# Hybrid S5 and LRU trunk with gated feed-forward and adaptive modulation

A Trainium2 kernel in Tile, and a series of changes to it. Each change is traced through the code, then its result is given.

The kernel runs an S5 mixing layer with a GLU, a feed-forward layer, an LRU layer and a second feed-forward layer on activations held in SBUF as `X` and, split into high and low F32R parts, as `H`. `Stream` walks one list of items: each item is loaded by DMA into one of four `raw` slots; `w` items are split into `wh` and `wl` pieces of up to eight blocks, four pieces at a time, while `p`, `a` and `q` items compute columns of the modulation vector `modr`. `next()`, `take()`, `used()` and `free()` hand pieces to TensorE and give them back, and `ahead()` steps further items until it meets a `q`, or a `w` while four pieces are live. Matmuls accumulate in PSUM banks, which ScalarE and VectorE copy out. Tile adds the semaphores and assigns slots, under a manual schedule.

## The inputs

The reference program's inputs, by name, type and shape:

~~~text
x: float32 [1, 256, 2048]
c: float32 [1, 2048]
norm_g: float32 [2, 2, 2048]
w_ada: float32 [2, 2048, 12288]
b_ada: float32 [2, 12288]
s5_w_in: float32 [1, 2048, 2048]
s5_lam_re: float32 [1, 128, 64]
s5_lam_im: float32 [1, 128, 64]
s5_log_dt: float32 [1, 128]
s5_b_re: float32 [1, 128, 64, 16]
s5_b_im: float32 [1, 128, 64, 16]
s5_c_re: float32 [1, 128, 16, 64]
s5_c_im: float32 [1, 128, 16, 64]
s5_d: float32 [1, 2048]
s5_w_glu: float32 [1, 2048, 4096]
lru_w_in: float32 [1, 2048, 5632]
lru_conv_w: float32 [1, 4, 1, 2816]
lru_conv_b: float32 [1, 2816]
lru_w_rg: float32 [1, 16, 176, 176]
lru_b_rg: float32 [1, 2816]
lru_w_ig: float32 [1, 16, 176, 176]
lru_b_ig: float32 [1, 2816]
lru_lam: float32 [1, 2816]
lru_w_out: float32 [1, 2816, 2048]
ffn_w_gu: float32 [2, 2048, 11264]
ffn_w_down: float32 [2, 5632, 2048]
final_g: float32 [2048]
~~~

## The kernel

This version passes the check below. Parts that the changes do not touch are left out, as marked.

~~~python
import math
from contextlib import ExitStack
import numpy as np
import concourse.bass as bass
import concourse.tile as tile
from concourse import mybir
from concourse._compat import with_exitstack
from concourse.masks import make_identity
F32 = mybir.dt.float32
F32R = mybir.dt.float32r
I32 = mybir.dt.int32
AF = mybir.ActivationFunctionType
ALU = mybir.AluOpType
ADD, SUB, MUL = ALU.add, ALU.subtract, ALU.mult
PSUM = bass.MemoryType.PSUM
P = 128
T = 256
MAGIC = 12582912.0
LOG2E = 1.4426950408889634
LN2_HI = 0.693359375
LN2_LO = -2.12194440e-4
TWO_PI_A = 6.28125
TWO_PI_B = 0.0019350051879882812
TWO_PI_C = 2.0 * math.pi - TWO_PI_A - TWO_PI_B
PI_LIM = 3.1415925
def bc(ap, axis, n):
    ap = ap.unsqueeze(axis)
    shape = list(ap.shape)
    shape[axis] = n
    return ap.to_broadcast(shape)
# ... lines 31 to 54 left out
class S5:
    def __init__(self, nc, const, gen, ps, lam, bcd, ident):
        self.nc, self.const, self.gen, self.ps = nc, const, gen, ps
        self.lam, self.bcd, self.ident = lam, bcd, ident
        self.work = None
        self.gt = {}
        self.bct = {}
    def load(self):
        self.lam_t = self.const.tile([P, 4, 64], F32, name="s5lam")
        self.nc.sync.dma_start(self.lam_t, self.lam)
    def load_bc(self, t):
        if t < 16:
            bct = self.gen.tile([P, 4, 4, 16], F32, tag="bct", bufs=2, name=f"bct{t}")
            self.nc.sync.dma_start(bct, self.bcd[t])
            self.bct[t] = bct
    def prep(self, w):
        nc, c = self.nc, self.const
        v, s = nc.vector, nc.scalar
        N = 64
        lr, li, ldt, self.dsk = (self.lam_t[:, i] for i in range(4))
        self.ag = c.tile([P, 2, N, 4], F32, name="s5ag")
        self.al = c.tile([P, 3, N, 5], F32, name="s5al")
        self.dec = c.tile([P, N], F32, name="s5dec")
        self.ph = c.tile([P, 2, 2, N, 8], F32, name="s5ph")
        self.gs = c.tile([P, 2, 4, 4, 32], F32, name="s5gs")
        self.ls = [c.tile([P, 2, 4, 5, 32], F32, name=f"s5ls{i}") for i in range(4)]
        self.d0 = [c.tile([P, 4, 64], F32, name=f"s5d0{i}") for i in range(2)]
        self.pT = self.ps.tile([P, 4, 4, 32], F32, tag="pt", bufs=1, name="s5pT")
# ... lines 83 to 87 left out
        def one(nm):
            return w.tile([P, N], F32, tag=nm, name=nm)
        def two(nm):
            return w.tile([P, 2, N], F32, tag=nm, name=nm)
        mm = w.tile([P, 2, N, 4], F32, name="prm")
        nn = w.tile([P, 2, N, 4], F32, name="prn")
# ... lines 94 to 97 left out
            def wide(x):
                if not k:
                    return bc(x, 1, 2)
                return bc(x, 2, k)
# ... lines 102 to 110 left out
        def normalise(a):
            m = mm[:, :, :, 0]
            v.tensor_tensor(m, a, a, MUL)
            v.tensor_tensor(m[:, 0], m[:, 0], m[:, 1], ADD)
            v.tensor_scalar(m[:, 0], m[:, 0], -0.5, 1.5, MUL, ADD)
            v.tensor_tensor(a, a, bc(m[:, 0], 1, 2), MUL)
# ... lines 117 to 195 left out
    def gen_gl(self, t):
# ... lines 197 to 202 left out
        B = [bct[:, i] for i in range(2)]
        C = [bct[:, 2 + i] for i in range(2)]
        m = [g.tile([P, 4, 5, 16], F32, tag=f"gm{i}", bufs=1, name=f"gm{i}_{t}") for i in range(2)]
        def prod(out, a, pw, n):
            e.tensor_tensor(out[:, :, 0:n], bc(a, 2, n), bc(pw, 3, 16), MUL)
# ... lines 208 to 222 left out
    def gen_p(self, t):
# ... lines 224 to 227 left out
        pt = g.tile([P, 2, 4, 8, 8], F32, tag="pt", bufs=2, name=f"pt{t}")
        lo = [bc(self.ph[:, i, 0, sl], 2, 8) for i in range(2)]
        hi = [bc(self.ph[:, i, 1, sl], 3, 8) for i in range(2)]
        for i, e in ((0, nc.gpsimd), (1, nc.vector if self.work else nc.gpsimd)):
            if e is nc.gpsimd:
                pm = [g.tile([P, 4, 8, 8], F32, tag=f"pm{j}", bufs=1, name=f"pm{i}{j}_{t}") for j in range(2)]
            else:
                pm = self.work.tile([P, 2, 4, 8, 8], F32, tag="sm", bufs=1, name=f"pm{i}_{t}")
# ... lines 236 to 242 left out
    def gen2(self, t):
# ... lines 244 to 248 left out
        def tr(i):
            if i == 0:
                d["G"] = g.tile([P, 2, 4, 128], F32, tag="G", bufs=2, name=f"G{t}")
            pg = self.ps.tile([P, 4, 128], F32, tag="pg", bufs=1, name=f"pg{t}_{i}")
            for r in range(4):
                nc.tensor.transpose(pg[:, r], gs[:, i, r], self.ident)
            nc.scalar.activation(d["G"][:, i], pg, AF.Copy)
        def tt(r, i):
            for q in range(4):
                nc.tensor.matmul(pt[32 * q:32 * q + 32, r, q:4], gs[:, i, r, 3], ls[:, i, r, 0:4 - q],
                                 start=(i == 0), stop=(i == 1), tile_position=(0, 32 * q), skip_group_check=True)
        def ev():
            d["T"] = g.tile([P, 4, 4, 32], F32, tag="T", bufs=3, name=f"T{t}")
            for r in range(4):
                nc.vector.scalar_tensor_tensor(d["T"][:, r], self.ident.rearrange("p (q c) -> p q c", c=32),
                                               self.dsk[:, 4 * t + r:4 * t + r + 1], pt[:, r], MUL, ADD)
# ... lines 265 to 267 left out
    def u2(self, t, u):
        nc = self.nc
        U = self.work.tile([P, 4, 64], F32, tag="U2", bufs=2, name=f"U2_{t}")
        for r in range(4):
            for q in range(4):
                nc.scalar.activation(U[32 * q:32 * q + 32, r], u[32 * r:32 * r + 32, 64 * q:64 * q + 64], AF.Copy)
        self.gt[t]["U"] = U
    def states(self, t):
# ... lines 276 to 280 left out
        G, U = d["G"], d["U"]
        st = {}
        def mm(i, rr):
            if i == 0 and rr == 0:
                st["pv"] = self.ps.tile([P, 2, 4, 64], F32, tag="pv", bufs=1, name=f"pv{t}")
            for r in (rr, rr + 1):
                nc.tensor.matmul(st["pv"][:, i, r], G[:, i, r], U[:, r], start=True, stop=True)
        def chain():
# ... lines 289 to 291 left out
            def wt(nm):
                return w.tile([P, 2, T], F32, tag=nm, bufs=1, name=f"{nm}_{t}")
# ... lines 294 to 300 left out
            S = w.tile([P, 2, 4, 64], F32, tag="S", bufs=1, name=f"S_{t}")
# ... lines 302 to 308 left out
    def outs(self, t, done):
# ... lines 310 to 315 left out
        def rnd(q, j):
            U, S, Tt = d["U"], d["S"], d["T"]
            if q == 0 and j == 0:
                st["py"] = self.ps.tile([P, 4, 64], F32, tag="py", bufs=1, name=f"py{t}")
# ... lines 320 to 329 left out
        def fin():
            del self.gt[t]
            done(t, st["py"].rearrange("p a b -> p (a b)"))
        return [lambda q=q: (rnd(q, 0), rnd(q, 1), rnd(q, 2)) for q in range(4)] + [fin]
class Stream:
    def __init__(self, nc, raw, spl, items, nraw, npiece, cond, condz, ones, raw_mod):
        self.nc, self.raw, self.spl = nc, raw, spl
        self.items, self.nraw, self.npiece = items, nraw, npiece
# ... lines 338 to 348 left out
    def load(self, upto):
        while self.loaded < min(upto, len(self.items)):
            kind, ap, n = self.items[self.loaded]
            t = self.raw.tile([P, 2048], F32, tag="raw", name=f"raw{self.loaded}")
            nk = n if kind == "w" else 16
            self.nc.sync.dma_start(t[:, 0:nk * P], ap)
            self.tiles[self.loaded] = t
            self.loaded += 1
    def step(self):
# ... lines 358 to 369 left out
        wh = self.spl.tile([P, 8, P], F32R, tag="wh", name=f"wh{i}_{a}")
        wl = self.spl.tile([P, 8, P], F32R, tag="wl", name=f"wl{i}_{a}")
# ... lines 372 to 382 left out
    def ada_a(self, t, n):
        self.nc.vector.tensor_tensor_reduce(t, t, self.cond, 1.0, 0.0, MUL, ADD, self.mod[:, n:n + 1])
    def ada_p(self, t, n):
        nc = self.nc
        q = n % 4
        if q == 0:
            self.bank = self.ps.tile([P, 512], F32, tag="pa", bufs=1, name=f"pa{n}")
# ... lines 390 to 394 left out
        if q == 3:
            rows = self.ew.tile([P, 512], F32, tag="par", bufs=1, name=f"par{n}")
# ... lines 397 to 399 left out
    def rows_out(self):
        if self.rows:
            nc, (rows, n) = self.nc, self.rows
            pc = self.ps.tile([P, 4], F32, tag="pc", bufs=1, name=f"pc{n}")
            for j in range(4):
                nc.tensor.matmul(pc[:, j:j + 1], rows[:, j * P:j * P + P], self.ones[:, 0:1], start=True, stop=True)
            nc.vector.tensor_copy(self.mod[:, n - 3:n + 1], pc)
            self.rows = None
    def fill(self, n):
        while n and self.done < len(self.items) and self.items[self.done][0] == "q":
            self.step()
            n -= 1
    def upto(self, n):
        while self.done < n:
            self.step()
    def ahead(self, n=1000):
        while n and self.done < len(self.items):
            kind = self.items[self.done][0]
            if kind == "q" or kind == "w" and self.live >= self.npiece:
                return
            self.step()
            n -= 1
    def next(self):
        if not self.pieces:
            self.ahead()
        self.cur = self.pieces.pop(0)
        return self.cur[0], self.cur[1]
    def used(self):
        if self.cur[2]:
            self.live -= 1
            self.ahead()
    def take(self, n):
        while len(self.pieces) < n:
            self.step()
        out, self.pieces = self.pieces[:n], self.pieces[n:]
        return out
    def free(self, n):
        self.live -= n
        self.ahead()
class Model:
    def __init__(self, ctx, tc, d, out):
        self.ctx, self.tc, self.nc, self.d, self.out = ctx, tc, tc.nc, d, out
        self.side = []
    def pump(self, n=1):
        while self.side and n:
            try:
                next(self.side[0])
                n -= 1
            except StopIteration:
                self.side.pop(0)
    def mac(self, bank, w, x, first, last):
        mm = self.nc.tensor.matmul
        wh, wl = w
        if first:
            mm(bank, wh, x, start=True, stop=False, skip_group_check=True)
            mm(bank[:, 0], wl, x[:, 0], start=False, stop=False, skip_group_check=True)
        else:
            mm(bank[:, 0], wl, x[:, 0], start=False, stop=False, skip_group_check=True)
            mm(bank, wh, x, start=False, stop=last, skip_group_check=True)
    def product(self, ps, rhs, nk, name):
        bank = ps.tile([P, 2, T], F32, tag="mm", name=name)
        for k in range(nk):
            self.mac(bank, self.st.next(), rhs(k), k == 0, k == nk - 1)
            self.st.used()
        return bank
    def product2(self, ps, rhs, names):
        banks = [ps.tile([P, 2, T], F32, tag="mm", name=n) for n in names]
        w = self.st.take(32)
        for k in range(16):
            for i in range(2):
                self.mac(banks[i], w[16 * i + k][0:2], rhs(k), k == 0, k == 15)
            if k % 8 == 7:
                self.st.free(2)
        return banks
    def halves(self, pool, bank, dst, name):
        nc = self.nc
        lo = pool.tile([P, T], F32, tag="evlo", bufs=2, name=f"lo_{name}")
        nc.scalar.activation(lo, bank[:, 1], AF.Copy)
        nc.vector.tensor_tensor(dst, bank[:, 0], lo, ADD)
    def split(self, dst, src):
        self.nc.scalar.activation(dst[:, 0], src, AF.Copy)
        self.nc.vector.tensor_tensor(dst[:, 1], src, dst[:, 0].bitcast(F32), SUB)
    def mods(self, layer, which):
        b = layer * 96 + which * 16
        m = self.mod[:, b:b + 16]
        self.nc.vector.tensor_tensor(m, self.modr[:, b:b + 16], self.bada[:, b:b + 16], ADD)
        return m
    def scale(self, layer, which):
        sc = self.mods(layer, 3 * which + 1)
        self.sh = self.mods(layer, 3 * which)
        self.gsc = self.gscs[:, layer, which]
        self.nc.vector.scalar_tensor_tensor(self.gsc, sc, 1.0, self.ng[:, 2 * layer + which], ADD, MUL)
    def sq_add(self, k):
        nc = self.nc
        if k == 0:
            nc.scalar.activation(self.acc, self.X[:, k], AF.Square)
            return
        sq = self.sqp.tile([P, T], F32, tag="sq", bufs=2, name=f"sq{k}")
        nc.scalar.activation(sq, self.X[:, k], AF.Square)
        if k < 15:
            nc.vector.tensor_tensor(self.acc, self.acc, sq, ADD)
        self.sq = sq
    def norm_stat(self, ps, name):
        nc, st = self.nc, self.st
        var = self.ew.tile([P, 2], F32, tag="var", bufs=1, name=f"var_{name}")
        rs = self.ew.tile([P, 2], F32, tag="rs", bufs=1, name=f"rs_{name}")
        banks = [ps.tile([P, 2, T], F32, tag="nrm", bufs=2, name=f"nrm{h}_{name}") for h in range(2)]
        for h in range(2):
            nc.tensor.matmul(banks[h][:, 0, 0:1], self.acc[:, h * P:h * P + P], self.ones[:, 0:1],
                             start=True, stop=False)
        st.ps, st.ew = ps, self.ew
        st.fill(2)
        for h in range(2):
            nc.tensor.matmul(banks[h][:, 0, 0:1], self.sq[:, h * P:h * P + P], self.ones[:, 0:1],
                             start=False, stop=True)
            nc.vector.tensor_scalar(var[:, h:h + 1], banks[h][:, 0, 0:1], 1.0 / 2048.0, 1e-6, MUL, ADD)
        nc.gpsimd.tensor_tensor(rs, var, self.mhalf, ALU.pow)
        st.fill(2)
        st.ahead(1)
        dg = self.ew.tile([P, 2, P], F32, tag="dgn", bufs=1, name=f"dgn_{name}")
        bank = ps.tile([P, 2, T], F32, tag="nrm", bufs=2, name=f"nrb_{name}")
        for h in range(2):
            nc.vector.tensor_scalar(dg[:, h], self.ident, rs[:, h:h + 1], None, MUL)
            nc.tensor.matmul(bank[:, 0, h * P:h * P + P], self.ones, dg[:, h], start=True, stop=True)
        st.ahead(1)
        return bank[:, 0]
    def norm_apply(self, rs, name):
        nc, st = self.nc, self.st
        ts = {}
        def scaled(k):
            ts[k] = self.ew.tile([P, T], F32, tag="nt1", bufs=4, name=f"nt{name}_{k}")
            nc.scalar.activation(ts[k], self.X[:, k], AF.Copy, scale=self.gsc[:, k:k + 1])
        rsb = self.ew.tile([P, T], F32, tag="rsb", bufs=1, name=f"rsb_{name}")
        for k in (1, 3, 5):
            scaled(k)
        nc.scalar.activation(rsb, rs, AF.Copy)
        def norm(k):
            if k >= 16:
                return
            if k % 2:
                nc.gpsimd.tensor_tensor(ts[k], ts[k], rsb, MUL)
            else:
                ts[k] = self.ew.tile([P, T], F32, tag="nt0", bufs=2, name=f"nt{name}_{k}")
                nc.vector.scalar_tensor_tensor(ts[k], self.X[:, k], self.gsc[:, k:k + 1], rs, MUL, MUL)
            nc.scalar.activation(self.H[:, k, 0], ts[k], AF.Identity, bias=self.sh[:, k:k + 1])
        def low(k):
            nc.vector.scalar_tensor_tensor(self.H[:, k, 1], ts[k], self.sh[:, k:k + 1],
                                           self.H[:, k, 0].bitcast(F32), ADD, SUB)
        norm(0)
        norm(1)
        norm(2)
        scaled(7)
        for k in range(0, 16, 2):
            low(k)
            norm(k + 3)
            norm(k + 4)
            low(k + 1)
            if k + 9 < 16:
                scaled(k + 9)
            if k == 2:
                st.rows_out()
    def modulate(self, ps, name):
        self.norm_apply(self.norm_stat(ps, name), name)
    def rhs_h(self, k):
        return self.H[:, k]
    def ffn(self, layer, perm, nxt):
        nc, tc = self.nc, self.tc
        with ExitStack() as c:
            hp = c.enter_context(tc.tile_pool(name=f"ffn{layer}", bufs=1))
            ps = c.enter_context(tc.tile_pool(name=f"ffnps{layer}", bufs=4, space=PSUM))
            self.ew = hp
            self.modulate(ps, f"f{layer}")
            hid = hp.tile([P, 22, 2, T], F32R, name=f"hid{layer}")
            for half in range(2):
                for j in range(22):
                    nm = f"{layer}_{half}_{j}"
                    if j == 0 and half == 0:
                        bg, bu = self.product2(ps, self.rhs_h, [f"g{nm}", f"u{nm}"])
                    else:
                        bg = self.product(ps, self.rhs_h, 16, f"g{nm}")
                        bu = self.product(ps, self.rhs_h, 16, f"u{nm}")
                    g = hp.tile([P, T], F32, tag="g", bufs=2, name=f"gs{nm}")
                    u = hp.tile([P, T], F32, tag="u", bufs=2, name=f"us{nm}")
                    self.halves(hp, bg, g, f"g{nm}")
                    nc.scalar.activation(g, g, AF.Silu)
                    self.halves(hp, bu, u, f"u{nm}")
                    nc.vector.tensor_tensor(u, g, u, MUL)
                    self.split(hid[:, j], u)
                    self.pump()
                if half == 0:
                    g2 = self.mods(layer, 5)
                elif nxt:
                    self.scale(*nxt)
                for m in range(16):
                    nm = f"{layer}_{half}_{m}"
                    bd = self.product(ps, lambda k: hid[:, k], 22, f"d{nm}")
                    x = self.X[:, m]
                    t = hp.tile([P, T], F32, tag="dt", bufs=2, name=f"dt{nm}")
                    gm = g2[:, m:m + 1]
                    nc.vector.scalar_tensor_tensor(t, bd[:, 1], gm, x, MUL, ADD)
                    if perm and half == 1:
                        nc.vector.scalar_tensor_tensor(
                            x.rearrange("p (m q) -> p q m", q=4), bd[:, 0].rearrange("p (q m) -> p q m", q=4), gm,
                            t.rearrange("p (q m) -> p q m", q=4), MUL, ADD)
                    else:
                        nc.vector.scalar_tensor_tensor(x, bd[:, 0], gm, t, MUL, ADD)
                    if half == 1:
                        self.sq_add(m)
                    self.pump()
    def s5_layer(self):
        nc, tc, d = self.nc, self.tc, self.d
        st = self.st
        Y = self.X
        with ExitStack() as c:
            const = c.enter_context(tc.tile_pool(name="s5c", bufs=1))
            gen = c.enter_context(tc.tile_pool(name="s5g", bufs=1))
            s5ps = c.enter_context(tc.tile_pool(name="s5ps", bufs=1, space=PSUM))
# ... lines 617 to 620 left out
            with tc.tile_pool(name="s5prep", bufs=1) as pw, tc.tile_pool(name="nps0", bufs=1, space=PSUM) as ps:
# ... lines 622 to 625 left out
                for i in range(32):
# ... lines 627 to 642 left out
                    if i == 22:
                        for k in range(16):
                            self.sq_add(k)
                st.rows_out()
                self.scale(0, 0)
            with tc.tile_pool(name="s5nrm", bufs=1) as pw, tc.tile_pool(name="nps1", bufs=1, space=PSUM) as ps:
                self.ew = pw
                self.modulate(ps, "s5")
            st.rows_out()
            s5.work = c.enter_context(tc.tile_pool(name="s5w", bufs=1))
            mm = c.enter_context(tc.tile_pool(name="s5mm", bufs=2, space=PSUM))
            st.ps, st.ew = mm, s5.work
            def gelu(t, py):
                nc.scalar.activation(Y[:, t], py, AF.Gelu_apprx_tanh)
            for t in range(18):
                fill = s5.outs(t - 2, gelu) + s5.states(t - 1) + s5.gen2(t + 1)
                if t < 16:
                    bank = mm.tile([P, T], F32, tag="mm", name=f"in{t}")
                    for k in range(16):
                        wh, wl = st.next()
                        h = self.H[:, k]
                        nc.tensor.matmul(bank, wh, h[:, 0], start=(k == 0), stop=False)
                        nc.tensor.matmul(bank, wh, h[:, 1], start=False, stop=False)
                        nc.tensor.matmul(bank, wl, h[:, 0], start=False, stop=(k == 15))
                        st.used()
                        n = -(-len(fill) // (16 - k))
# ... lines 669 to 677 left out
                if t == 16:
                    for k in range(15):
                        self.split(self.H[:, k], Y[:, k])
            self.split(self.H[:, 15], Y[:, 15])
            st.rows_out()
        with ExitStack() as c:
            wk = c.enter_context(tc.tile_pool(name="glu", bufs=1))
            ps = c.enter_context(tc.tile_pool(name="glups", bufs=4, space=PSUM))
            nc.sync.dma_start(self.X, d["x"])
            g1 = None
            for m in range(16):
                if m == 0:
                    bv, bg = self.product2(ps, self.rhs_h, ["v0", "gt0"])
                else:
                    bv = self.product(ps, self.rhs_h, 16, f"v{m}")
                    bg = self.product(ps, self.rhs_h, 16, f"gt{m}")
                if m == 0:
                    g1 = self.mods(0, 2)
                if m == 15:
                    self.scale(0, 1)
                v = wk.tile([P, T], F32, tag="v", bufs=2, name=f"vv{m}")
                g = wk.tile([P, T], F32, tag="g", bufs=2, name=f"gg{m}")
                self.halves(wk, bv, v, f"v{m}")
                self.halves(wk, bg, g, f"gt{m}")
                nc.scalar.activation(g, g, AF.Sigmoid)
                nc.vector.scalar_tensor_tensor(v, v, g1[:, m:m + 1], g, MUL, MUL)
                nc.vector.tensor_tensor(self.X[:, m], self.X[:, m], v, ADD)
                self.sq_add(m)
    def lru_prep(self, const, pw):
        nc, d, v = self.nc, self.d, self.nc.vector
        self.prm = prm = const.tile([P, 8, 22], F32, name="lrup")
        nc.sync.dma_start(prm, d["lruv"])
        self.nh = const.tile([P, 2, 22], F32, name="lrunh")
        self.hb = const.tile([P, 2, 22], F32, name="lruhb")
# ... lines 712 to 714 left out
        z, w, q, sm, a = (pw.tile([P, 22], F32, name=f"lp{i}") for i in range(5))
        v.tensor_scalar(z, lam, -1.0, None, MUL)
        v.tensor_tensor(a, lam, z, ALU.min)
        yield from exp_ops(nc, [pw.tile([P, 22], F32, name=f"lex{i}") for i in range(7)], w, a)
        v.tensor_scalar(q, w, 2.0, None, ADD)
# ... lines 720 to 732 left out
    def lru_layer(self):
        nc, tc, d = self.nc, self.tc, self.d
        v, s, e = nc.vector, nc.scalar, nc.gpsimd
        with ExitStack() as c:
            big = c.enter_context(tc.tile_pool(name="lrub", bufs=1))
            ps = c.enter_context(tc.tile_pool(name="lrups", bufs=4, space=PSUM))
            prm = self.prm
            xb = big.tile([P, 22, T], F32, name="xb")
            xr = [big.tile([P, T + 4], F32, name=f"xr{i}") for i in range(2)]
            for i in range(2):
                v.memset(xr[i][:, 0:4], 0.0)
            with tc.tile_pool(name="lrun", bufs=1) as nw, tc.tile_pool(name="lrunps", bufs=1, space=PSUM) as nps:
                self.ew = nw
                self.modulate(nps, "lru")
            rps = c.enter_context(tc.tile_pool(name="lrurps", bufs=2, space=PSUM))
            wk = c.enter_context(tc.tile_pool(name="lruw", bufs=1))
# ... lines 749 to 752 left out
            def load_ri(j):
                if j < 22:
                    n = offs[j + 1] - offs[j]
                    wri[j] = wk.tile([P, 4, 2, P], F32, tag="wri", bufs=2, name=f"wri{j}")
                    nc.sync.dma_start(wri[j][:, 0:n], d["lruri"][:, offs[j]:offs[j + 1]])
            load_ri(0)
            load_ri(1)
            R = [dict() for _ in range(22)]
            G = [dict() for _ in range(22)]
            def wt(nm, j, bufs):
                return wk.tile([P, T], F32, tag=nm, bufs=bufs, name=f"{nm}{j}")
            def r0(j):
                ks = lru_ks(j)
                w = wri.pop(j)
                R[j]["ps"] = rps.tile([P, 2, T], F32, tag="ri", bufs=2, name=f"ri{j}")
                for i in range(2):
                    for a, k in enumerate(ks):
                        nc.tensor.matmul(R[j]["ps"][:, i], w[:, a, i], xb[:, k],
                                         start=(a == 0), stop=(a == len(ks) - 1))
                load_ri(j + 2)
            def r1(j):
                r = R[j]
                for nm in ("tr", "ti", "tau", "ex"):
                    r[nm] = wt(nm, j, 4 if nm != "tr" else 2)
                for i, nm in enumerate(("tr", "ti")):
                    s.activation(r[nm], r["ps"][:, i], AF.Tanh, bias=self.hb[:, i, j:j + 1], scale=0.5)
                for i, (nm, f) in enumerate((("tau", AF.Tanh), ("ex", AF.Exp))):
                    n = self.nh[:, i, j:j + 1]
                    s.activation(r[nm], r["tr"], f, bias=n, scale=n)
            def r2(j):
                r = R[j]
                r["a"] = wt("av", j, 4)
                tau, ex, a = r["tau"], r["ex"], r["a"]
                v.tensor_scalar(ex, ex, 0.5, 0.5, MUL, ADD)
                v.scalar_tensor_tensor(r["ti"], r["ti"], 1.0, xb[:, j], ADD, MUL)
                v.scalar_tensor_tensor(a, tau, -1.0, ex, ADD, MUL)
                v.scalar_tensor_tensor(ex, a, 2.0, ex, ADD, MUL)
                v.scalar_tensor_tensor(a, tau, 1.0, ex, ADD, MUL)
            def r3(j):
                if j % 2 == 0:
                    return
                for i in (j - 1, j):
                    s.activation(R[i]["tau"], R[i]["tau"], AF.Sqrt, scale=-1.0)
                for i in (j - 1, j):
                    r = R[i]
                    e.tensor_tensor(r["ti"], r["ti"], r["ex"], MUL)
                    e.tensor_tensor(r["tau"], r["tau"], r["ti"], MUL)
            def r4(j):
                if j % 2 == 0:
                    return
                for i in (j - 1, j):
                    v.tensor_tensor_scan(xb[:, i], R[i]["a"], R[i]["tau"], 0.0, MUL, ADD)
                    R[i].clear()
            def g0(j):
                G[j]["ps"] = self.product(ps, self.rhs_h, 16, f"lg{j}")
            def g1(j):
                g = G[j]
                g["g"], g["q"] = wt("gl", j, 3), wt("gq", j, 3)
                self.halves(wk, g["ps"], g["g"], f"lg{j}")
                s.activation(g["q"], g["g"], AF.Square)
            def g2(j):
                g = G[j]
                v.tensor_scalar(g["q"], g["q"], 0.044715, 1.0, MUL, ADD)
                e.tensor_tensor(g["q"], g["q"], g["g"], MUL)
                s.activation(g["q"], g["q"], AF.Tanh, scale=0.7978845608028654)
            def g3(j):
                g = G[j]
                v.scalar_tensor_tensor(g["g"], g["q"], 1.0, g["g"], ADD, MUL)
                v.scalar_tensor_tensor(xb[:, j], g["g"], 0.5, xb[:, j], MUL, MUL)
                g.clear()
                if j < 6:
                    self.split(dst[j], xb[:, j])
            ext = big.tile([P, 6, 2, T], F32R, name="yext")
            dst = [ext[:, k] for k in range(6)] + [self.H[:, k] for k in range(16)]
            def x0(j):
                if j < 2:
                    bank = first[j]
                else:
                    bank = self.product(ps, self.rhs_h, 16, f"xb{j}")
                x = xr[j % 2]
                self.halves(wk, bank, x[:, 4:], f"xb{j}")
                s.activation(xb[:, j], x[:, 4:], AF.Identity, bias=prm[:, 4, j:j + 1], scale=prm[:, 3, j:j + 1])
                for q in range(2, -1, -1):
                    v.scalar_tensor_tensor(xb[:, j], x[:, 1 + q:1 + q + T], prm[:, q, j:j + 1], xb[:, j], MUL, ADD)
            first = self.product2(ps, self.rhs_h, ["xb0", "xb1"])
            steps = ((x0, 0), (g0, 22), (r0, 3), (r4, 6), (r3, 5), (r2, 4), (r1, 3), (g3, 24), (g2, 23), (g1, 22))
            for it in range(46):
                for f, lag in steps:
                    if 0 <= it - lag < 22:
                        f(it - lag)
                if it == 44:
                    for k in range(6, 14):
                        self.split(dst[k], xb[:, k])
            for k in range(14, 22):
                self.split(dst[k], xb[:, k])
            g1v = self.mods(1, 2)
            for m in range(16):
                if m == 14:
                    self.scale(1, 1)
                bd = self.product(ps, lambda k: dst[k], 22, f"wo{m}")
                x = self.X[:, m]
                t = wk.tile([P, T], F32, tag="dt", bufs=2, name=f"dto{m}")
                gm = g1v[:, m:m + 1]
                v.scalar_tensor_tensor(t, bd[:, 1], gm, x, MUL, ADD)
                v.scalar_tensor_tensor(x, bd[:, 0], gm, t, MUL, ADD)
                self.sq_add(m)
    def run(self):
        nc, tc, ctx, d = self.nc, self.tc, self.ctx, self.d
        const = ctx.enter_context(tc.tile_pool(name="const", bufs=1))
        main = ctx.enter_context(tc.tile_pool(name="main", bufs=1))
        raw = ctx.enter_context(tc.tile_pool(name="raw", bufs=NRAW))
        spl = ctx.enter_context(tc.tile_pool(name="spl", bufs=NPIECE))
        self.ident = const.tile([P, P], F32, name="ident")
        make_identity(nc, self.ident)
        self.ones = const.tile([P, P], F32, name="ones")
        nc.vector.memset(self.ones, 1.0)
        self.mhalf = const.tile([P, 2], F32, name="mhalf")
        nc.vector.memset(self.mhalf, -0.5)
        condz = const.tile([P, 16, 32], F32, name="condz")
        nc.vector.memset(condz, 0.0)
        condt = const.tile([P, 16], F32, name="condt")
        nc.sync.dma_start(condt, d["ct"])
        nc.scalar.activation(condz[:, :, 0], condt, AF.Silu)
        self.bada = const.tile([P, 192], F32, name="bada")
        self.ng = const.tile([P, 5, 16], F32, name="ng")
        self.modr = const.tile([P, 192], F32, name="modr")
        self.mod = const.tile([P, 192], F32, name="mod")
        self.gscs = const.tile([P, 2, 2, 16], F32, name="gscs")
        self.acc = const.tile([P, T], F32, name="acc")
        self.sqp = const
        cond = main.tile([P, 2048], F32, name="cond")
        self.X = main.tile([P, 16, T], F32, name="X")
        self.H = main.tile([P, 16, 2, T], F32R, name="H")
        def ada(a, b):
            return [(KINDS[n], d["wada"][n], n) for n in range(a, b)]
        def mix(w, a, num, den=1, lead=0):
            o, a = [], list(a)
            acc = 0
            for i, x in enumerate(w):
                o.append(x)
                acc += num if i >= lead else 0
                while a and acc >= den:
                    o.append(a.pop(0))
                    acc -= den
            return o + a
        win = [("w", d["s5win"][m], 16) for m in range(16)]
        wglu = [("w", d["s5glu"][m], 16) for m in range(32)]
        gu = [[[("w", d[f"gu{l}"][h, m], 16) for m in range(44)] for h in range(2)] for l in range(2)]
        dn = [[[("w", d[f"dn{l}"][h, m], 11) for m in range(32)] for h in range(2)] for l in range(2)]
        lin = [("w", d["lruin"][m], 16) for m in range(44)]
        lout = [("w", d["lruout"][m], 11) for m in range(32)]
        items = ada(0, 32) + mix(win, ada(32, 60), 7, 4)
        items += mix(wglu, ada(60, 80), 2, 3) + gu[0][0][:1] + ada(80, 84) + mix(gu[0][0][1:], ada(84, 96), 1, 2)
        items += mix(dn[0][0], ada(96, 106), 1, 3) + mix(gu[0][1], ada(106, 130), 11, 20)
        items += mix(dn[0][1], ada(130, 140), 1, 3)
        items += lin[:1] + ada(140, 144) + lin[1:22] + mix(lin[22:] + lout, ada(144, 176), 2, 3)
        items += gu[1][0][:1] + ada(176, 180) + mix(gu[1][0][1:], ada(180, 192), 1, 2)
        items += dn[1][0] + gu[1][1] + dn[1][1]
        assert sorted(x[2] for x in items if x[0] != "w") == list(range(192))
        self.st = Stream(nc, raw, spl, items, NRAW, NPIECE, cond, condz, self.ones, self.modr)
        self.st.load(NRAW)
        nc.sync.dma_start(self.ng, d["gains"])
# ... lines 915 to 917 left out
        with ExitStack() as c:
            lp = c.enter_context(tc.tile_pool(name="lrup", bufs=1))
            self.side.append(self.lru_prep(lp, lp))
            self.ffn(0, True, (1, 0))
            self.lru_layer()
        self.ffn(1, False, None)
        with ExitStack() as c:
            self.ew = c.enter_context(tc.tile_pool(name="fin", bufs=1))
            ps = c.enter_context(tc.tile_pool(name="finps", bufs=1, space=PSUM))
            rs = self.norm_stat(ps, "fin")
            for k in range(16):
                o = self.ew.tile([P, T], F32, tag="o", bufs=4, name=f"o{k}")
                nc.vector.scalar_tensor_tensor(o, self.X[:, k], self.ng[:, 4, k:k + 1], rs, MUL, MUL)
                nc.sync.dma_start(self.out[k], o)
NRAW = 4
NPIECE = 4
KINDS = "p" * 32 + "ppppaaaappppaaaappppaaaapppp" + "a" * 20 + "q" * 4 + "a" * 56 + "q" * 4 + "a" * 32 + "q" * 4 + "a" * 12
def lru_ks(j):
    b0, b1 = (128 * j) // 176, (128 * j + 127) // 176
    return list(range((176 * b0) // 128, (176 * (b1 + 1) - 1) // 128 + 1))
@with_exitstack
def trunk(ctx, tc, d, out):
    with tc.manual_schedule():
        Model(ctx, tc, d, out).run()
def lay_out(i):
    def blocks(w, nk):
        K, M = w.shape
        return w.reshape(K // (P * nk), nk, P, M // P, P).transpose(3, 0, 2, 1, 4).reshape(-1, P, nk * P)
    def pair(w, nk):
        b = blocks(w, nk)
        h = b.shape[0] // 2
        return np.stack([b[:h], b[h:]], 1).reshape(b.shape)
    def cols(a):
        a = a.reshape(a.shape[:-1] + (a.shape[-1] // P, P))
        return np.moveaxis(a, -1, 0)
# ... lines 953 to 956 left out
    w = i["w_ada"].transpose(0, 2, 1).reshape(192, P, 2048)
    o["wada"] = np.empty_like(w)
    for n, k in enumerate(KINDS):
        if k == "a":
            o["wada"][n] = w[n]
        elif n % 4 == 0:
            q = i["w_ada"][n // 96][:, n % 96 * P:n % 96 * P + 512]
# ... lines 964 to 968 left out
    def states(a):
        return a.reshape(64, 2, 64).transpose(1, 2, 0).reshape(P, 64)
# ... lines 971 to 973 left out
    def group(a):
        return a.reshape(16, 4, 2, 64, 16).transpose(0, 2, 3, 1, 4).reshape(16, P, 4, 16)
    o["s5bc"] = np.stack([group(i["s5_b_re"][0]), group(i["s5_b_im"][0]),
                          group(i["s5_c_re"][0].transpose(0, 2, 1)), group(i["s5_c_im"][0].transpose(0, 2, 1))], 2)
    o["lruin"] = np.concatenate(np.split(blocks(i["lru_w_in"][0], 16), 2)[::-1], 0)
    o["lruout"] = blocks(i["lru_w_out"][0], 11)
    o["lruv"] = cols(np.concatenate([i["lru_conv_w"][0][:, 0], i["lru_conv_b"], i["lru_b_rg"], i["lru_b_ig"],
                                     i["lru_lam"]], 0))
# ... lines 982 to 991 left out
    for l in range(2):
        g = pair(i["ffn_w_gu"][l], 16)
        o[f"gu{l}"] = g.reshape(2, 44, P, 2048)
        w = i["ffn_w_down"][l]
        o[f"dn{l}"] = np.stack([blocks(w[:2816], 11), blocks(w[2816:], 11)], 0)
    return {k: np.ascontiguousarray(v) for k, v in o.items()}
def kernel(**inputs):
    import concourse.bacc as _bacc
    from concourse.bass_utils import run_bass_kernel_spmd as _run
    nc = _bacc.Bacc("TRN2", target_bir_lowering=False, num_devices=1)
    arrays, d = {}, {}
    for name, a in lay_out({k: np.asarray(v) for k, v in inputs.items()}).items():
        arrays[f"in_{name}"] = a
        d[name] = nc.dram_tensor(f"in_{name}", a.shape, mybir.dt.from_np(a.dtype), kind="ExternalInput").ap()
    out = nc.dram_tensor("out_0_dram", (16, P, T), F32, kind="ExternalOutput").ap()
# ... lines 1007 to 1012 left out
~~~

## The check

Each version is built for the chip and then run in the instruction-level simulator with its race detector on. The run must end, and the outputs must be finite and agree with the reference within bounds. A version can fail by a data race (a PSUM bank conflict among them), a semaphore race, a deadlock, NaN or inf, wrong values, a read of memory that it has not written, or a refusal by the build. The simulator fills memory that was never written with NaN and refuses most reads of bytes that still belong to an earlier tile. Tile gives a tile its slot at its first write; tiles of one tag take their slots in the order in which the code first writes them, while other ready work may be reordered; a deadlock over slots is found when the kernel is built.

## Change 1, to the kernel above

~~~diff
--- before.py
+++ after.py
@@ -521,7 +521,6 @@
         for h in range(2):
             nc.vector.tensor_scalar(dg[:, h], self.ident, rs[:, h:h + 1], None, MUL)
             nc.tensor.matmul(bank[:, 0, h * P:h * P + P], self.ones, dg[:, h], start=True, stop=True)
-        st.ahead(1)
         return bank[:, 0]
     def norm_apply(self, rs, name):
         nc, st = self.nc, self.st
@@ -558,6 +557,8 @@
                 scaled(k + 9)
             if k == 2:
                 st.rows_out()
+                st.hold = False
+                st.ahead()
     def modulate(self, ps, name):
         self.norm_apply(self.norm_stat(ps, name), name)
     def rhs_h(self, k):
~~~

The change removes the closing `st.ahead(1)` from `norm_stat` and, after `rows_out()` in `norm_apply`, sets `st.hold` to False and calls `st.ahead()` without a limit. Two things are to be checked: whether the `wh` and `wl` pieces written there take only slots whose last matmuls are already emitted, and whether every `pa` bank that `ada_p` opens there is completed and copied out before its pool closes.

`spl` has `NPIECE = 4` slots per tag, and a `wh` tile holds 8 of the 16 blocks of a `win` tile. The first consumer is `wh, wl = st.next()` in the S5 loop. `ahead()` refuses a `w` once `self.live >= self.npiece`, so it splits `win[0]` and `win[1]` into four unused slots and stops at `win[2]`. These pieces wait for no matmul.

`mix(win, ada(32, 60), 7, 4)` begins `win[0]`, 32, `win[1]`, 33, 34, `win[2]`, 35, 36, `win[3]`. Blocks 32 to 34 are `p` and run here, with `st.ps` set to `nps1`. Block 32 opens `pa`; of its group, only block 35 has `q == 3`. `nps1` closes with the bank open.

`s5ps` takes four banks, and `s5mm` needs the other four (two `mm`, `pa`, `pc`), that bank's space included. The matmuls into `in0` wait for it. Block 35 is emitted by `used()` behind them, after `win[2]`, and the manual schedule keeps TensorE's matmuls in the order in which the code writes them. The pieces of `win[2]` need `wh` slots which those same matmuls free. Its `raw` tile therefore stays; with 35, 36 and `win[3]` it fills all four `raw` slots, and the next load waits forever.

Verdict: it deadlocks.

Result: the version deadlocked.

~~~text
DeadlockException: Deadlock detected!
Tile raw41_1027 (needed by I-1028, InstDMACopy from kernel.py::354) is waiting for a slot of tag 'raw' of pool 'raw' (bufs=4); all of that tag's slots are held by raw37_850, raw38_860, raw39_866, raw40_993.
If the tiles on a line above must be live at the same time, raise bufs= for their tag or give some of them another tag.
  line 1008, in kernel: with tile.TileContext(nc) as tc:
~~~

## Change 2, to the kernel above

~~~diff
--- before.py
+++ after.py
@@ -679,7 +679,6 @@
                     for k in range(15):
                         self.split(self.H[:, k], Y[:, k])
             self.split(self.H[:, 15], Y[:, 15])
-            st.rows_out()
         with ExitStack() as c:
             wk = c.enter_context(tc.tile_pool(name="glu", bufs=1))
             ps = c.enter_context(tc.tile_pool(name="glups", bufs=4, space=PSUM))
@@ -957,7 +956,7 @@
     w = i["w_ada"].transpose(0, 2, 1).reshape(192, P, 2048)
     o["wada"] = np.empty_like(w)
     for n, k in enumerate(KINDS):
-        if k == "a":
+        if k != "p":
             o["wada"][n] = w[n]
         elif n % 4 == 0:
             q = i["w_ada"][n // 96][:, n % 96 * P:n % 96 * P + 512]
~~~

The change removes the `st.rows_out()` that follows the last `split` in the S5 mixing block, and makes `lay_out` store the `q` blocks of `wada` in the form used for `a` blocks. Two things are to be checked: whether the layout of each `q` block is the one its `step()` computes with, and whether the last `rows` reach `self.mod` before `scale(0, 1)` reads those columns.

In the kernel above a `q` block shares the `elif n % 4 == 0` branch with the `p` blocks, which cuts 512 columns of `w_ada` for a group of four. The diff gives it `w[n]`, the transposed form, and leaves `step()` alone. A `step()` that is right for the grouped form computes wrong columns 80–83, 140–143 and 176–179 from the new one.

The last `p` group is 56–59, at the tail of `mix(win, ada(32, 60), 7, 4)`. Block 59 has `q == 3` and makes the `par` rows; `rows_out()` then writes `self.mod[:, n - 3:n + 1]` of `Stream`, which was constructed with `self.modr`. The removed call stood between that group and the GLU block. GLU items `ada(60, 80)` are all `a` and write only their own columns. At `m == 15`, `scale(0, 1)` calls `mods(0, 3)`, which reads `self.modr[:, 48:64]`. The next printed `rows_out()` is in the `norm_apply` of the feed-forward layer, later.

Columns 56 to 59 are thus read unwritten. The layout fault is met second: its first blocks are stepped by `st.fill(2)` in that later norm, and they spoil only values.

Verdict: it reads memory that it has not written, or goes out of bounds.

Result: the version read memory that it had not written, or went out of bounds.

~~~text
RuntimeError: Attempt to read data for sbuf tensor modr_85 (id: 13) accessed memory that's partially uninitialized
~~~

## Change 3, to the kernel above

~~~diff
--- before.py
+++ after.py
@@ -462,13 +462,14 @@
             self.mac(bank, self.st.next(), rhs(k), k == 0, k == nk - 1)
             self.st.used()
         return bank
-    def product2(self, ps, rhs, names):
-        banks = [ps.tile([P, 2, T], F32, tag="mm", name=n) for n in names]
-        w = self.st.take(32)
-        for k in range(16):
+    def product2(self, ps, rhs, names, nk=16, n=16):
+        banks = [ps.tile([P, 2, T], F32, tag="mm", name=nm) for nm in names]
+        for k in range(nk):
+            if k % n == 0:
+                w = self.st.take(2 * n)
             for i in range(2):
-                self.mac(banks[i], w[16 * i + k][0:2], rhs(k), k == 0, k == 15)
-            if k % 8 == 7:
+                self.mac(banks[i], w[n * i + k % n][0:2], rhs(k), k == 0, k == nk - 1)
+            if w[k % n][2]:
                 self.st.free(2)
         return banks
     def halves(self, pool, bank, dst, name):
@@ -806,20 +807,13 @@
             def g0(j):
                 G[j]["ps"] = self.product(ps, self.rhs_h, 16, f"lg{j}")
             def g1(j):
-                g = G[j]
-                g["g"], g["q"] = wt("gl", j, 3), wt("gq", j, 3)
-                self.halves(wk, g["ps"], g["g"], f"lg{j}")
-                s.activation(g["q"], g["g"], AF.Square)
+                G[j]["g"] = wt("gl", j, 3)
+                self.halves(wk, G[j]["ps"], G[j]["g"], f"lg{j}")
             def g2(j):
-                g = G[j]
-                v.tensor_scalar(g["q"], g["q"], 0.044715, 1.0, MUL, ADD)
-                e.tensor_tensor(g["q"], g["q"], g["g"], MUL)
-                s.activation(g["q"], g["q"], AF.Tanh, scale=0.7978845608028654)
+                s.activation(G[j]["g"], G[j]["g"], AF.Gelu_apprx_tanh)
             def g3(j):
-                g = G[j]
-                v.scalar_tensor_tensor(g["g"], g["q"], 1.0, g["g"], ADD, MUL)
-                v.scalar_tensor_tensor(xb[:, j], g["g"], 0.5, xb[:, j], MUL, MUL)
-                g.clear()
+                v.tensor_tensor(xb[:, j], G[j]["g"], xb[:, j], MUL)
+                G[j].clear()
                 if j < 6:
                     self.split(dst[j], xb[:, j])
             ext = big.tile([P, 6, 2, T], F32R, name="yext")
@@ -840,16 +834,14 @@
                 for f, lag in steps:
                     if 0 <= it - lag < 22:
                         f(it - lag)
-                if it == 44:
-                    for k in range(6, 14):
-                        self.split(dst[k], xb[:, k])
-            for k in range(14, 22):
-                self.split(dst[k], xb[:, k])
+                for k in {43: range(6, 8), 44: range(8, 16), 45: range(16, 22)}.get(it, ()):
+                    self.split(dst[k], xb[:, k])
             g1v = self.mods(1, 2)
+            wo = self.product2(ps, lambda k: dst[k], ["wo0", "wo1"], 22, 11)
             for m in range(16):
                 if m == 14:
                     self.scale(1, 1)
-                bd = self.product(ps, lambda k: dst[k], 22, f"wo{m}")
+                bd = wo[m] if m < 2 else self.product(ps, lambda k: dst[k], 22, f"wo{m}")
                 x = self.X[:, m]
                 t = wk.tile([P, T], F32, tag="dt", bufs=2, name=f"dto{m}")
                 gm = g1v[:, m:m + 1]
@@ -900,12 +892,13 @@
         gu = [[[("w", d[f"gu{l}"][h, m], 16) for m in range(44)] for h in range(2)] for l in range(2)]
         dn = [[[("w", d[f"dn{l}"][h, m], 11) for m in range(32)] for h in range(2)] for l in range(2)]
         lin = [("w", d["lruin"][m], 16) for m in range(44)]
-        lout = [("w", d["lruout"][m], 11) for m in range(32)]
+        lout = [("w", d["lruout"][m], 11) for m in [0, 2, 1, 3] + list(range(4, 32))]
         items = ada(0, 32) + mix(win, ada(32, 60), 7, 4)
         items += mix(wglu, ada(60, 80), 2, 3) + gu[0][0][:1] + ada(80, 84) + mix(gu[0][0][1:], ada(84, 96), 1, 2)
-        items += mix(dn[0][0], ada(96, 106), 1, 3) + mix(gu[0][1], ada(106, 130), 11, 20)
-        items += mix(dn[0][1], ada(130, 140), 1, 3)
-        items += lin[:1] + ada(140, 144) + lin[1:22] + mix(lin[22:] + lout, ada(144, 176), 2, 3)
+        items += mix(dn[0][0], ada(96, 108), 3, 8) + mix(gu[0][1], ada(108, 134), 12, 20)
+        items += mix(dn[0][1], ada(134, 140) + ada(144, 150), 3, 8)
+        items += lin[:1] + ada(140, 144) + mix(lin[1:22], ada(150, 156), 1, 3)
+        items += mix(lin[22:], ada(156, 166), 1, 2) + mix(lout, ada(166, 176), 1, 3)
         items += gu[1][0][:1] + ada(176, 180) + mix(gu[1][0][1:], ada(180, 192), 1, 2)
         items += dn[1][0] + gu[1][1] + dn[1][1]
         assert sorted(x[2] for x in items if x[0] != "w") == list(range(192))
~~~

The change generalises `product2` and uses it for `wo0` and `wo1`, replaces the hand-written GELU by `Gelu_apprx_tanh`, moves the `dst` splits earlier, and reorders `lout` and the `ada` items. Two things are to be checked: whether `product2` pairs each `lout` piece with its bank, `dst[k]` and `free(2)`, and whether `ada_a` has written all the columns that `scale(1, 1)` reads at `m == 14`.

`blocks(w, 11)` puts the two halves of output block m at indices 2m and 2m + 1, and `lout` now begins 0, 2, 1, 3. At `k == 0`, `take(22)` returns the first halves of blocks 0 and 1; at `k == 11` it returns the second halves. `w[n * i + k % n]` therefore meets `banks[i]` and `dst[k]`. Both items have 11 blocks, so their pieces end at the same `k`, and `free(2)` follows both `mac` calls. Each `dst[k]` from 6 on is split after `g3(k)` at `it` = k + 24 and after `g0(21)`, the last reader of `H`, at `it` 43.

`scale(1, 1)` reads columns 144 to 175. Blocks 144–149 lie in the `dn[0][1]` list, 150–155 among `lin[1:22]`, 156–165 among `lin[22:]`. Blocks 166–175 follow every third `lout` item, so 175 stands behind the 30th. After `wo13`, 28 items are used up. No `q` stands in this stretch, so `ahead()` stops here only at a `w` with four pieces live, and the 29th and 30th items supply exactly four. Block 175 comes before the 31st item, so its `ada_a` is emitted before `m == 14`, and Tile orders the read after it.

Verdict: it passes the check.

Result: the version passed the check.

## Change 4, on top of change 3

~~~diff
--- before.py
+++ after.py
@@ -829,15 +829,19 @@
                 for q in range(2, -1, -1):
                     v.scalar_tensor_tensor(xb[:, j], x[:, 1 + q:1 + q + T], prm[:, q, j:j + 1], xb[:, j], MUL, ADD)
             first = self.product2(ps, self.rhs_h, ["xb0", "xb1"])
-            steps = ((x0, 0), (g0, 22), (r0, 3), (r4, 6), (r3, 5), (r2, 4), (r1, 3), (g3, 24), (g2, 23), (g1, 22))
+            steps = ((x0, 0), (g0, 22), (r0, 4), (r4, 7), (r3, 6), (r2, 5), (r1, 4), (g3, 24), (g2, 23), (g1, 22))
             for it in range(46):
                 for f, lag in steps:
                     if 0 <= it - lag < 22:
                         f(it - lag)
-                for k in {43: range(6, 8), 44: range(8, 16), 45: range(16, 22)}.get(it, ()):
-                    self.split(dst[k], xb[:, k])
+            ys = [6]
+            def y(k):
+                while ys[0] < min(k + 6, 22):
+                    self.split(dst[ys[0]], xb[:, ys[0]])
+                    ys[0] += 1
+                return dst[k]
+            wo = self.product2(ps, y, ["wo0", "wo1"], 22, 11)
             g1v = self.mods(1, 2)
-            wo = self.product2(ps, lambda k: dst[k], ["wo0", "wo1"], 22, 11)
             for m in range(16):
                 if m == 14:
                     self.scale(1, 1)
@@ -897,8 +901,8 @@
         items += mix(wglu, ada(60, 80), 2, 3) + gu[0][0][:1] + ada(80, 84) + mix(gu[0][0][1:], ada(84, 96), 1, 2)
         items += mix(dn[0][0], ada(96, 108), 3, 8) + mix(gu[0][1], ada(108, 134), 12, 20)
         items += mix(dn[0][1], ada(134, 140) + ada(144, 150), 3, 8)
-        items += lin[:1] + ada(140, 144) + mix(lin[1:22], ada(150, 156), 1, 3)
-        items += mix(lin[22:], ada(156, 166), 1, 2) + mix(lout, ada(166, 176), 1, 3)
+        items += lin[:1] + ada(140, 144) + lin[1:22]
+        items += mix(lin[22:], ada(150, 162), 3, 5) + mix(lout, ada(162, 176), 1, 2, 4)
         items += gu[1][0][:1] + ada(176, 180) + mix(gu[1][0][1:], ada(180, 192), 1, 2)
         items += dn[1][0] + gu[1][1] + dn[1][1]
         assert sorted(x[2] for x in items if x[0] != "w") == list(range(192))
~~~

The change delays `r0` to `r4` by one iteration, moves the splits of `dst[6]` onward into a function `y` called by `product2`, and redistributes `ada(150, 176)` over `lin` and `lout`. Two things are to be checked: whether each `dst[k]` is split after its last `xb` update and before its matmul, and whether every `ada_a` column that `scale(1, 1)` reads is written before `m == 14`.

`g3(j)` makes the last update of `xb[:, j]` at `it` = j + 24, so the final one is at 45, and `r4(21)` with lag 7 runs at 28. `product2` starts after the loop. It evaluates `rhs(k)` before each `mac`, and `y(k)` first splits every index below `min(k + 6, 22)`. Indices 0 to 5 were split in `g3`; index 6 is split at `k` = 1, index 21 at `k` = 16. Each split follows its update and precedes its matmul.

`scale(1, 1)` calls `mods(1, 4)` with b = 96 + 64, which reads `self.modr[:, 160:176]`. `mix(lout, ada(162, 176), 1, 2, 4)` counts from position 4 and adds one block at positions 5, 7, and so on to 31. Block 174 stands behind position 29, block 175 behind position 31.

After `wo13`, positions 0 to 27 are used up. Positions 28 and 29 supply four pieces, two per item of 11 blocks, so `kind == "w" and self.live >= self.npiece` makes `ahead()` return before position 31 is stepped. `ada_a` for block 175 is emitted after the read at `m == 14`. Column 175 of `modr` is read unwritten.

Verdict: it reads memory that it has not written, or goes out of bounds.

Result: the version read memory that it had not written, or went out of bounds.

~~~text
RuntimeError: Attempt to read data for sbuf tensor modr_85 (id: 13) accessed memory that's partially uninitialized
~~~

## Change 5, to the kernel above

~~~diff
--- before.py
+++ after.py
@@ -456,9 +456,11 @@
         else:
             mm(bank[:, 0], wl, x[:, 0], start=False, stop=False, skip_group_check=True)
             mm(bank, wh, x, start=False, stop=last, skip_group_check=True)
-    def product(self, ps, rhs, nk, name):
+    def product(self, ps, rhs, nk, name, last=False):
         bank = ps.tile([P, 2, T], F32, tag="mm", name=name)
         for k in range(nk):
+            if last and k == nk - 1:
+                self.st.hold = True
             self.mac(bank, self.st.next(), rhs(k), k == 0, k == nk - 1)
             self.st.used()
         return bank
@@ -515,7 +517,6 @@
             nc.vector.tensor_scalar(var[:, h:h + 1], banks[h][:, 0, 0:1], 1.0 / 2048.0, 1e-6, MUL, ADD)
         nc.gpsimd.tensor_tensor(rs, var, self.mhalf, ALU.pow)
         st.fill(2)
-        st.ahead(1)
         dg = self.ew.tile([P, 2, P], F32, tag="dgn", bufs=1, name=f"dgn_{name}")
         bank = ps.tile([P, 2, T], F32, tag="nrm", bufs=2, name=f"nrb_{name}")
         for h in range(2):
~~~

The change gives `product` a `last` argument, False by default, that sets `st.hold` before the final step, and removes the `st.ahead(1)` after the second `st.fill(2)` in `norm_stat`. Two things are to be checked: whether `next()` and `take()` still find every piece they hand out after one `st.ahead(1)` fewer, and whether `st.hold` leaves `ahead()` stepping every item that later code needs.

`take()` loops `while len(self.pieces) < n: self.step()`, `next()` calls `ahead()` on an empty list, and the closing `st.ahead(1)` stays. In the S5 norm the item behind `ada(0, 32)` is `win[0]`, so that call supplies the first blocks for `next()`. When a piece ends, `used()` lowers `live`, and an unlimited `ahead()` refills to four or stops at the next `q`. In the first feed-forward norm, the two `fill(2)` calls take `q` blocks 80–83, and weight items follow. `take(32)` in `product2` steps whatever is missing before its first `mac`. Its two items of 16 blocks make four pieces, which fit the four `spl` slots.

Every printed call of `product` passes four arguments, so `last` is False and the assignment to `st.hold` is not executed. The conditions in `ahead()` do not read `hold`. `scale(0, 1)` at `m == 15` reads columns 48 to 79. `rows_out()` after the last S5 split delivers 56–59. Block 79 stands behind `wglu[29]`, and the products for `m == 15` have already consumed `wglu[30]` and `wglu[31]`, so it was stepped earlier. In the last norm the items are exhausted, and one `ahead(1)` fewer changes nothing there.

Verdict: it passes the check.

Result: the version passed the check.
